# A change to a kernel

A Trainium2 kernel in raw Bass. Each change is traced through the code before it is run; then its result is given, and at the end why.

## The inputs

From the reference program:

~~~python
D_MODEL = 1024
BATCH = 1
SEQ = 256
DEPTH = 1
D_MIX = 512
N_BRANCH = 3
GLA_HEADS = 4
GLA_DK = 64
GLA_DV = 128
GLA_RANK = 16
GLA_TAU = 16.0
GLA_CHUNK = 64
POOL_WINDOWS = (2, 4, 8, 16)
POOL_GROUPS = 4
POOL_GC = D_MIX // POOL_GROUPS
MOBA_HEADS = 8
MOBA_DH = D_MIX // MOBA_HEADS
MOBA_BLOCK = 256
MOBA_TOPK = 3
MOBA_QBLOCK = 128
D_FF = -(-8 * D_MODEL // (3 * 256)) * 256
EPS = 1e-6
NEG = -1e30
IN_SIZES = (GLA_HEADS * GLA_DK, GLA_HEADS * GLA_DK, GLA_HEADS * GLA_DV, GLA_RANK,
            GLA_HEADS * GLA_DV, D_MIX, D_MIX, D_MIX, D_MIX, N_BRANCH * D_MODEL)
D_IN = sum(IN_SIZES)
D_FF_2 = 2816
HEAD_DIM = 64
NSA_HEADS = 8
NSA_KV_GROUPS = 2
NSA_HPG = NSA_HEADS // NSA_KV_GROUPS
CMP_BLOCK = 32
CMP_STRIDE = 16
CMP_HIDDEN = 256
SEL_BLOCK = 64
SEL_TOP_N = 16
SEL_Q_BLOCK = 64
WINDOW = 512
WIN_Q_BLOCK = 128
FOX_HEADS = 8
FOX_Q_BLOCK = 128
MEM_LEN = 256
MEM_HEADS = 4
MEM_HEAD_DIM = D_MODEL // MEM_HEADS
NUM_BUCKETS = 32
MAX_DISTANCE = 128
RMS_EPS = 1e-6
def setup_inputs(seed=0):
    out = dict(first_inputs(seed))
    for name, value in second_inputs(seed + 1).items():
        if name != "x":
            out[name + "_2"] = value
    return out
def setup_inputs(seed=0):
    import zlib
    import numpy as np
    out = dict(_drawn_inputs(seed))
    spreads = {}
    factors = {'gla_b_g': 2.933,
     'ffn1_norm_2': 8.0,
     'mix_norm_2': 8.0,
     'cmp_pos_k_2': 8.0,
     'cmp_pos_v_2': 3.42,
     'mem_q_norm_2': 8.0,
     'mem_kv_norm_2': 8.0,
     'ffn2_norm_2': 23.991,
     'final_norm_2': 8.378}
    for name, (base, spread) in spreads.items():
        noise = np.random.default_rng([zlib.crc32(name.encode()), seed]).standard_normal(out[name].shape)
        drawn = base * np.exp(spread * noise) if base else spread * noise
        out[name] = __import__('jax').numpy.asarray(drawn.astype(out[name].dtype))
    for name, factor in factors.items():
        out[name] = (out[name] * factor).astype(out[name].dtype)
    return out
~~~

## The kernel

This version passes the check below. Parts that the changes do not touch are left out, as marked.

~~~python
from contextlib import ExitStack
import numpy as np
import concourse.bass as bass
from concourse import mybir
F32 = mybir.dt.float32
F32R = mybir.dt.float32r
U8 = mybir.dt.uint8
ALU = mybir.AluOpType
ACT = mybir.ActivationFunctionType
AX = mybir.AxisListType.X
NEG = -1e30
EPS = 1e-6
T = 256
D = 1024
# ... lines 15 to 20 left out
def _cols(*spans):
    return np.concatenate([np.arange(a, b) for a, b in spans])
def weight_chunks():
    out = []
    def add(name, weight, cols, rows):
        out.append((name, weight, cols, rows))
    def halves(name, weight, rows):
        for n in range(2):
            add(f"{name}{n}", weight, _cols((512 * n, 512 * n + 512)), rows)
    def ffn(name, gate, up, down):
        for c in range(11):
            add(f"{name}gu{c}", (gate, up), _cols((256 * c, 256 * c + 256)), D)
        halves(f"{name}dn", down, FF)
    for name, a, b in (("qk", 0, 512), ("g1", 1024, 1040), ("gv", 512, 1024), ("gr", 1040, 1552),
                       ("pu", 1552, 2064), ("mq", 2064, 2576), ("mk", 2576, 3088), ("mv", 3088, 3600)):
        add(name, "w_in", _cols((a, b)), D)
    for n in range(6):
        add(f"gt{n}", "w_in", _cols((3600 + 512 * n, 4112 + 512 * n)), D)
    halves("br0", "w_branch_a", 512)
    halves("br1", "w_branch_b", 512)
    halves("br2", "w_branch_c", 512)
    halves("wo", "w_out", D)
# ... lines 43 to 64 stand in the diff
    return out
def unit_plan():
    units, chunks, at = [], {}, 0
    for name, weight, cols, rows in weight_chunks():
        n = len(cols) * (2 if isinstance(weight, tuple) else 1)
# ... lines 70 to 81 left out
def constants():
# ... lines 83 to 111 left out
    sel = np.zeros((8, 8, 128), f)
    for h in range(8):
        sel[h, h] = -1
    return {"c_cst": c, "c_masks": masks, "c_alibi": alibi, "c_hot": hot, "c_sel": sel.reshape(8, 1024)}
COLS = {}
for _n, _w in (("norm_mix_pre", 8), ("norm_ffn_pre", 8), ("pool_scale", 4), ("gla_b_g", 2), ("ffn1_norm_2", 8),
               ("mix_norm_2", 8), ("mem_q_norm_2", 8), ("mem_kv_norm_2", 8), ("ffn2_norm_2", 8), ("mix_b_forget_2", 1)):
    COLS[_n] = (sum(w for _, w in COLS.values()), _w)
N_COLS = sum(w for _, w in COLS.values())
class Queue:
# ... lines 122 to 128 left out
    def put(self, fn, *after):
# ... lines 130 to 132 left out
        return self.last
    @property
    def last(self):
# ... lines 136 to 168 left out
class Split:
    def __init__(self, hi, lo, first, n):
        self.hi, self.lo, self.first, self.tok = hi, lo, first, [None] * n
    def h(self, k):
        return self.hi[:, self.first + k, :]
    def l(self, k):
        return self.lo[:, self.first + k, :]
def build(nc, io):
    with ExitStack() as ctx:
        def sem(name):
            return ctx.enter_context(nc.semaphore(name))
        P, A, V = Queue(sem("s_pe")), Queue(sem("s_act")), Queue(sem("s_dve"))
        G = Queue(sem("s_pool"))
        SP, AD = DmaQueue(), DmaQueue()
# ... lines 183 to 187 left out
        def at(name, shape, dt, off):
            return nc.alloc_sbuf_tensor_at(name, shape, dt, offset=off)
# ... lines 190 to 197 left out
        x = fixed("x", [128, 2, D])
        hT_hi = fixed("hT_hi", [128, 8, T], F32R)
        hT_lo = fixed("hT_lo", [128, 8, T], F32R)
        cst = fixed("cst", [128, C_ALL])
        cols = fixed("cols", [128, N_COLS])
        row = fixed("row", [128, D])
# ... lines 204 to 209 left out
        rTs = [fixed(f"rT{i}", [128, T]) for i in range(2)]
# ... lines 211 to 214 left out
        class Phase:
            def __init__(self, tag):
                self.tag, self.off = tag, arena
            def new(self, name, shape, dt=F32, off=None):
                size = (int(np.prod(shape[1:])) * (1 if dt == U8 else 4) + 31) // 32 * 32
                o = self.off if off is None else off
                t = at(f"{self.tag}_{name}", shape, dt, o)
                if off is None:
                    self.off += size
                assert max(self.off, o + size) <= limit, (name, self.off - limit)
                return t
# ... lines 226 to 232 left out
        GR, SR = Ring(banks[0:4]), Ring(banks[4:8])
        def load(q, name, out, in_, *after):
            return q.put(sem("l_" + name), cnt, out, in_, *after)
        def bcast(ap, n):
            return bass.AP(tensor=ap.tensor, offset=ap.offset, ap=[[0, 128], [1, n]])
        xin = io["x"].rearrange("a (k p) d -> p (a k) d", p=128)
        t_x = [load(SP, f"x{t}", x[:, t, :], xin[:, t, :]) for t in range(2)]
        t_cst = load(AD, "cst", cst[:, :], io["c_cst"])
        t_cols = load(AD, "cols", cols[:, :], io["cols"])
        def col(name, i):
            return cols[:, COLS[name][0] + i:COLS[name][0] + i + 1]
        units, chunks, _ = unit_plan()
        raw_tok, split_tok, used_tok = {}, {}, {}
        nxt = [0]
        def fetch(u, *after):
            if u < len(units):
                off, k, n, _ = units[u]
                src = bass.AP(tensor=io["wflat"].tensor, offset=off, ap=[[k * n, 128], [1, k * n]])
                raw_tok[u] = SP.put(S_RAW[u % NRAW], cnt, raw[u % NRAW][:, 0:k * n], src, *after)
        for u in range(NRAW):
            fetch(u)
        def split_to(u):
            while nxt[0] <= min(u, len(units) - 1):
                i = nxt[0]
                _, k, n, _ = units[i]
                r, h, l = (b[i % m][:, 0:k * n] for b, m in ((raw, NRAW), (whi, NSPL), (wlo, NSPL)))
                pe = [used_tok[i - NSPL]] if i >= NSPL else []
                ta = A.put(lambda e, r=r, h=h: e.activation(h, r, ACT.Copy), raw_tok[i], *pe)
# ... lines 261 to 264 left out
        tasks = []
        def tick():
            for t in list(tasks):
                if next(t, "end") == "end":
                    tasks.remove(t)
        def drain(*which):
            which = which or tuple(tasks)
            while any(t in tasks for t in which):
                tick()
        def spawn(gen):
            tasks.append(gen)
            return gen
        def gemm_a(name, xs, evac, mid={}):
            ids = chunks[name]
            slots = [GR.get(), GR.get()]
            for j, u in enumerate(ids):
                _, kt, n, k0 = units[u]
                split_to(u + AHEAD)
                if j in mid:
                    mid[j]()
                hi = whi[u % NSPL][:, 0:kt * n].rearrange("p (k n) -> p k n", n=n)
                lo = wlo[u % NSPL][:, 0:kt * n].rearrange("p (k n) -> p k n", n=n)
                toks = [xs.tok[k0 + k] for k in range(kt)] + [split_tok[u]]
                if j == 0:
                    toks += slots[0].free + slots[1].free
                def mm(e, first=j == 0, last=j == len(ids) - 1, kt=kt, n=n, k0=k0, hi=hi, lo=lo):
                    for k in range(kt):
                        for t in range(2):
                            o = slots[t].ap[:, 0:n]
                            xh = xs.h(k0 + k)[:, t * 128:t * 128 + 128]
                            xl = xs.l(k0 + k)[:, t * 128:t * 128 + 128]
                            e.matmul(o, xh, hi[:, k, :], start=first and k == 0, stop=False)
                            e.matmul(o, xh, lo[:, k, :], start=False, stop=False)
                            r = e.matmul(o, xl, hi[:, k, :], start=False, stop=last and k == kt - 1)
                    return r
                tp = used_tok[u] = P.put(mm, *toks)
                tick()
            for t in range(2):
                slots[t].free = evac(t, slots[t].ap, tp)
        def gemm_b(name, xs, evac, mid={}):
            ids = chunks[name]
            n = units[ids[0]][2]
            slots = [GR.get() for _ in range(n // 256)]
            for j, u in enumerate(ids):
                _, kt, n, k0 = units[u]
                split_to(u + AHEAD)
                if j in mid:
                    mid[j]()
                hi = whi[u % NSPL][:, 0:kt * n].rearrange("p (k n) -> p k n", n=n)
                lo = wlo[u % NSPL][:, 0:kt * n].rearrange("p (k n) -> p k n", n=n)
                toks = [xs.tok[k0 + k] for k in range(kt)] + [split_tok[u]]
                if j == 0:
                    for s in slots:
                        toks += s.free
                def mm(e, first=j == 0, last=j == len(ids) - 1, kt=kt, n=n, k0=k0, hi=hi, lo=lo):
                    for f in range(n // 128):
                        o = slots[f // 2].ap[:, 256 * (f % 2):256 * (f % 2) + 256]
                        c = slice(128 * f, 128 * f + 128)
                        for k in range(kt):
                            e.matmul(o, hi[:, k, c], xs.h(k0 + k), start=first and k == 0 and f % 2 == 0,
                                     stop=False, skip_group_check=True)
                            e.matmul(o, lo[:, k, c], xs.h(k0 + k), start=False, stop=False, skip_group_check=True)
                            r = e.matmul(o, hi[:, k, c], xs.l(k0 + k), start=False,
                                         stop=last and k == kt - 1, skip_group_check=True)
                    return r
                tp = used_tok[u] = P.put(mm, *toks)
                tick()
            for i, s in enumerate(slots):
                s.free = evac(i, s.ap, tp)
        def gemm_s(name, xs, evac):
            (u,) = chunks[name]
            _, kt, n, k0 = units[u]
# ... lines 337 to 350 left out
        def to_split(dst, d0, n, src, after, scale=None):
            for f in range(0, n, 2):
                s = SR.get()
                def tr(e, f=f, s=s):
                    for i in range(2):
                        for t in range(2):
                            r = e.transpose(s.ap[:, 256 * i + 128 * t:256 * i + 128 * t + 128],
                                            src(t)[:, 128 * (f + i):128 * (f + i) + 128], ident)
                    return r
                tp = P.put(tr, t_cst, *s.free, *after)
                s.free = [split_psum(dst, d0 + f, s.ap, tp, scale and [scale(f), scale(f + 1)])]
        def split_psum(dst, k, ps, tp, scale=None):
# ... lines 363 to 387 left out
        class Norm:
            def __init__(self, i, name, dst, src):
                self.i, self.name, self.dst, self.src = i, name, dst, src
                self.ss, self.s2, self.r = (stat[:, 8 * i + a:8 * i + b] for a, b in ((0, 4), (4, 6), (6, 8)))
                self.rT = rTs[i % 2]
                self.tok = {}
            def half(self, n, after):
                to_split(self.dst, 4 * n, 4, lambda t: self.src[:, t, 512 * n:512 * n + 512], after,
                         lambda f: col(self.name, 4 * n + f))
            def squares(self, n, after):
                for t in range(2):
                    a = A.put(lambda e, t=t: e.activation(
                        junk[:, :], self.src[:, t, 512 * n:512 * n + 512], ACT.Square,
                        accum_out=self.ss[:, 2 * n + t:2 * n + t + 1]), *after, *junk_tok)
                    junk_tok[:] = [a]
                self.tok[n] = a
            def root(self):
                t = V.put(lambda e: e.tensor_tensor(self.s2, self.ss[:, 0:2], self.ss[:, 2:4], ALU.add),
                          self.tok[0], self.tok[1])
                self.tr = rstd(self.r, self.s2, 2, 1.0 / D, t)
            def across(self):
                for t in range(2):
                    a = V.put(lambda e, t=t: e.tensor_scalar(diag[:, t, :], ident, self.r[:, t:t + 1], None, ALU.mult),
                              self.tr, t_cst, *diag_free)
                s = SR.get()
                def mm(e):
                    for t in range(2):
                        r = e.matmul(s.ap[:, 128 * t:128 * t + 128], ones[:, :], diag[:, t, :], start=True, stop=True)
                    return r
                tp = P.put(mm, a, t_ones, *s.free)
                diag_free[:] = [tp]
                self.trT = V.put(lambda e: e.tensor_copy(self.rT[:, :], s.ap[:, 0:T]), tp, V.last)
                s.free = [self.trT]
            def rest(self, wait=2):
                self.root()
                for _ in range(wait):
                    yield
                self.across()
            def wide(self, p=128, n=2):
                return self.rT[0:p, :].unsqueeze(1).to_broadcast([p, n, T])
        def everything():
            return [q.last for q in (P, A, V, G) if q.n]
        def residual_rms(name, xs, fb, w_tok, x_tok, nrm, mid={}):
            ss, s2, r = small(4), small(2), small(2)
            tok = {}
# ... lines 433 to 455 left out
        def residual(name, xs, factor, x_tok, nrm, mid={}):
            out = [None, None]
            def rest(n, toks, last):
                if not last:
                    yield
                nrm.half(n, toks)
                nrm.squares(n, toks)
                if last:
                    yield from nrm.rest()
# ... lines 465 to 473 left out
            drain()
            return list(out), rest(1, list(out), True) if nrm else None
        hT = Split(hT_hi, hT_lo, 0, 8)
        def start(gen):
            spawn(gen)
            tick()
        def ffn(tag, nrm, mid, finish):
# ... lines 481 to 488 left out
            here = everything()
# ... lines 490 to 500 left out
            for c in range(11):
                tok = {}
# ... lines 503 to 512 left out
            return finish(f"{tag}dn", hid, fb, {10: drain})
# ... lines 514 to 520 left out
        def attention(Pb, PT, score, bias, value, after, vtok, out, prior=(), order=(0, 2, 4, 6, 1, 3, 5, 7)):
# ... lines 522 to 621 left out
        nm1 = Norm(0, "norm_mix_pre", hT, x)
        for n in range(2):
            nm1.half(n, t_x)
        for n in range(2):
            nm1.squares(n, t_x)
        spawn(nm1.rest(2))
        done = {}
# ... lines 629 to 635 left out
        br = Split(br_hi, br_lo, 0, 8)
        brc = Split(hT_hi, hT_lo, 0, 4)
        first = {}
        def gla():
# ... lines 640 to 645 left out
            tp = P.put(lg, first["g1"], t_wg2, *s2.free)
            for f in range(2):
                z = s2.ap[:, 256 * f:256 * f + 256]
                ta = A.put(lambda e, f=f, z=z: e.activation(lab[:, f, :], z, ACT.Abs, bias=col("gla_b_g", f)), tp, t_cols)
# ... lines 650 to 654 left out
            ta = A.put(lambda e: e.activation(lab[:, :, :], lab[:, :, :], ACT.Exp, scale=-1.0), ta)
            ta = A.put(lambda e: e.activation(lab[:, :, :], lab[:, :, :], ACT.Ln, bias=1.0), ta)
# ... lines 657 to 663 left out
            for pr in range(2):
                b = bcum[:, pr, :]
                for i, m in enumerate(MASKS):
                    bv = b.rearrange("p (n c) -> p n c", c=2 * m)
                    ev = lE[:, i, :].rearrange("p (n c) -> p n c", c=2 * m)
                    nb = T // (2 * m)
# ... lines 670 to 686 left out
                ta = A.put(lambda e: e.activation(lE[:, :, :], lE[:, :, :], ACT.Exp, scale=1.0 / 16), tv)
                yield
                for dst, src in ((lQ, gqk[:, pr, :]), (lK, gqk[:, 2 + pr, :])):
                    wide = src.unsqueeze(1).to_broadcast([128, 8, T])
# ... lines 691 to 695 left out
                for par in range(2):
                    pa = slice(64 * par, 64 * par + 64)
                    h = 2 * pr + par
                    for j in range(2):
                        for half in range(2):
                            s = SR.get()
                            def lv(e, s=s, pa=pa, j=j, half=half, pr=pr):
                                for i in range(4):
                                    l = 4 * half + i
# ... lines 705 to 708 left out
                            tp = P.put(lv, tq, *s.free)
                            for i in range(4):
                                tv = V.put(lambda e, s=s, i=i, j=j, h=h, half=half: e.copy_predicated(
                                    acc[:, j, h, :], msk[:, 4 * half + i, :], s.ap[:, 128 * i:128 * i + 128]), tp, tz, t_msk, tv)
# ... lines 713 to 715 left out
                    tp = P.put(lambda e, s=s, pa=pa: e.matmul(s.ap[:, 0:128], lK[pa, 7, 0:128], lQ[pa, 7, 128:256],
                                                              start=True, stop=True), tq, *s.free)
                    tv = A.put(lambda e, s=s, h=h: e.activation(acc[:, 2, h, :], s.ap[:, 0:128], ACT.Copy), tp, tz)
# ... lines 719 to 721 left out
            ends = [A.last, V.last]
            yield
            for j in range(2):
# ... lines 725 to 732 left out
                tp = P.put(ov, *ends, done["gv"], *s.free)
                ss = small(4)
                for h in range(4):
                    ta = A.put(lambda e, s=s, h=h, j=j, ss=ss: e.activation(
# ... lines 737 to 747 left out
            to_split(br, 0, 4, lambda t: gr[:, t, :], [tv])
            done["gla"] = [A.last, V.last, P.last]
        def pool():
# ... lines 751 to 772 left out
            for g in range(0, 4, 2):
# ... lines 774 to 778 left out
                tp = P.put(pm, t, t_wpl, *s.free)
                s.free = [split_psum(br, 4 + g, s.ap, tp, [col("pool_scale", g), col("pool_scale", g + 1)])]
            done["pool"] = [P.last]
        def moba():
            t_alibi = load(SP, "alibi", alibi[:, :], io["c_alibi"], *done["gla"])
            for _ in range(3):
# ... lines 785 to 796 left out
            yield from attention(Pb, PT, score, bias, lambda h, k: mv[:, k, 64 * h:64 * h + 64],
                                 [done["mq"], done["mk"], t_alibi], [done["mv"]], out, done["gla"])
        gemm_b("qk", hT, evac_gqk)
        def evac_tm(key, out, nrm):
            def evac(t, ps, tp):
                o = out[:, t, :]
                done[key] = A.put(lambda e: e.activation(o, ps[:, 0:o.shape[-1]], ACT.Identity, scale=nrm.r[:, t:t + 1]),
                                  tp, nrm.tr)
                return [done[key]]
            return evac
# ... lines 807 to 809 left out
        gemm_s("g1", hT, evac_g1)
        gemm_a("gv", hT, evac_tm("gv", gv, nm1))
        t_gla = spawn(gla())
        tgr = []
        def evac_gr(t, ps, tp):
            a = A.put(lambda e: e.activation(gr[:, t, :], ps[:, :], ACT.Silu, scale=nm1.r[:, t:t + 1]), tp, nm1.tr)
# ... lines 816 to 819 left out
        gemm_a("gr", hT, evac_gr)
# ... lines 821 to 827 left out
        def keep_b(key, out, nrm, scale=1.0):
            def evac(i, ps, tp):
                p2 = ps[:, :].rearrange("p (i t) -> p i t", i=2)
                done[key] = V.put(lambda e: e.scalar_tensor_tensor(
                    out=out[:, 2 * i:2 * i + 2, :], in0=p2, scalar=scale, in1=nrm.wide(), op0=ALU.mult, op1=ALU.mult),
                    tp, nrm.trT)
                return [done[key]]
            return evac
        gemm_b("pu", hT, evac_pu)
        spawn(pool())
        gemm_b("mq", hT, keep_b("mq", mq, nm1, 0.125))
        gemm_b("mk", hT, keep_b("mk", mk, nm1))
        gemm_a("mv", hT, evac_tm("mv", mv, nm1))
        t_moba = None
        gtok = {}
        for n in range(6):
            def evac(t, ps, tp, n=n):
                gtok[n, t] = A.put(lambda e: e.activation(gates[:, t, 512 * n:512 * n + 512], ps[:, :], ACT.Sigmoid,
                                                           scale=nm1.r[:, t:t + 1]), tp, nm1.tr)
                return [gtok[n, t]]
            gemm_a(f"gt{n}", hT, evac)
            if t_moba is None and not any(q is t_gla for q in tasks):
                t_moba = spawn(moba())
        drain()
        if t_moba is None:
            t_moba = spawn(moba())
            drain()
        mt = {}
        def branch(i, xs, k0):
            sub = Split(xs.hi, xs.lo, xs.first + k0, 4)
            sub.tok = xs.tok[k0:k0 + 4]
            for n in range(2):
# ... lines 860 to 871 left out
                gemm_a(f"br{i}{n}", sub, evac)
        branch(0, br, 0)
        to_split(brc, 0, 4, lambda t: yc[:, t, :], [done["yc"]])
        branch(1, br, 4)
        branch(2, brc, 0)
        to_split(br, 0, 8, lambda t: mixed[:, t, :], [mt[t, n] for t in range(2) for n in range(2)])
        A.wait(everything())
        nm_f0 = Norm(1, "norm_ffn_pre", hT, x)
        x_tok = residual_rms("wo", br, fb1, t_row, t_x, nm_f0)
        nm_f1 = Norm(2, "ffn1_norm_2", hT, x)
        def fin0(name, hid, fb, mid):
            t_row2 = load(SP, "row2", row[:, :], bcast(io["norm_ffn_post"], D), *x_tok)
            return residual_rms(name, hid, fb, t_row2, x_tok, nm_f1, mid)
        x_tok = ffn("f0", nm_f0, {}, fin0)
        nm_m2 = Norm(3, "mix_norm_2", hT, x)
# ... lines 887 to 907 stand in the diff
        otmp = m2.new("otmp", [128, 8, 64], off=r_off)
        w2k = m2.new("w2k", [128, 2, 128])
        w2v = m2.new("w2v", [128, 2, 64])
        gel = [m2.new(f"gel{i}", [128, 2, 30]) for i in range(2)]
        Pc = m2.new("Pc", [128, 8, 16], off=m2.off)
        ps_nat = m2.new("pos", [128, 2, 128])
        posT = m2.new("posT", [128, 2, 16])
        kcT = m2.new("kcT", [128, 32])
        vc = m2.new("vc", [128, 2, 64])
        gf = m2.new("gf", [128, 2, 32])
        gfT = m2.new("gfT", [128, T])
        onsa, ofox = m2.new("onsa", [128, 2, 512]), m2.new("ofox", [128, 2, 512])
        fx = m2.new("fx", [128, 3, 256], off=m2.off)
# ... lines 921 to 928 stand in the diff
        lp = [load(SP, f"pos{i}", ps_nat[0:16, i, :], io[n].rearrange("a (i r) d -> (a i) (r d)", r=2), *early)
              for i, n in enumerate(("cmp_pos_k_2", "cmp_pos_v_2"))]
        t_hot = load(SP, "hot", hot[0:33, :], io["c_hot"], *early)
        t_tbl = load(SP, "tbl", tbl[0:32, :], io["rel_bias_table_2"], *early)
# ... lines 933 to 939 stand in the diff
            s0 = SR.get()
            tp = P.put(lambda e: e.matmul(s0.ap[0:8, :], tbl[0:33, :], hot[0:33, :], start=True, stop=True),
                       t_hot, t_tbl, tz, *s0.free)
            tv = V.put(lambda e: e.tensor_copy(Xr[0:8, :], s0.ap[0:8, :]), tp)
            s0.free = [tv]
            td = load(SP, "scr", scr, Xr[0:8, :], tv)
            td = load(SP, "wide", wide, bcast(scr, 4096), td)
            done["rel"] = []
            for qb in range(2):
# ... lines 949 to 951 left out
                done["rel"].append(load(SP, f"rel{qb}", dst, src, td))
            s = SR.get()
            def tr(e):
                for i in range(2):
                    r = e.transpose(s.ap[:, 16 * i:16 * i + 16], ps_nat[0:16, i, :], ident[0:16, 0:16])
                return r
# ... lines 958 to 963 stand in the diff
                src = io[n].rearrange("a (i p) h -> p (a i) h", p=128)
                for j in range(0, 16, 4):
                    lw[i].append(load(SP, f"w1{i}{j}", w1[i][:, j:j + 4, :], src[:, j:j + 4, :], *here))
                    yield
        spawn(rel_bias())
        spawn(load_w1())
        def evac_kv(i, ps, tp):
            p2 = ps[:, :].rearrange("p (i t) -> p i t", i=2)
            tp = V.put(lambda e: e.tensor_tensor(p2, p2, nm_m2.wide(), ALU.mult), tp, nm_m2.trT)
            for g in range(2):
                for half in range(2):
                    pa = slice(64 * half, 64 * half + 64)
                    src = ps[pa, 256 * g + half:256 * g + 256:2].rearrange("p (c j) -> p j c", j=8)
                    for top_half in range(2):
# ... lines 978 to 980 left out
                        t = V.put(lambda e, o=o, sv=sv, pt=pt: e.tensor_tensor(o, sv, pt, ALU.add), tp, done["posT"], *here)
# ... lines 982 to 988 left out
        def nsa():
            for i in range(2):
                s = SR.get()
                def c1(e, s=s, i=i):
                    for f in range(2):
                        for j in range(16):
                            r = e.matmul(s.ap[:, 32 * f:32 * f + 30], w1[i][:, j, 128 * f:128 * f + 128],
                                         R[i][:, j, :, :].rearrange("p g c -> p (g c)"), start=j == 0, stop=j == 15)
                    return r
                tp = P.put(c1, done["R", i], *lw[i], *s.free)
                ta = A.put(lambda e, s=s, i=i: e.activation(
# ... lines 1000 to 1012 left out
            tp = P.put(c2, ta, *l2, *s.free)
# ... lines 1014 to 1020 left out
            for qb in range(2):
# ... lines 1022 to 1032 left out
                tp = P.put(sc, tk, done["qn"], *ss[0].free, *ss[1].free)
# ... lines 1034 to 1042 left out
                tr = V.put(lambda e, co=co, rec=rec, qb=qb: e.tensor_tensor(co, rec, gf[:, qb, 8:16], ALU.mult), tr, done["gf"])
# ... lines 1044 to 1046 left out
                sl = [SR.get(), SR.get()]
                def tr8(e, sl=sl, n=n):
                    for h in range(8):
                        r = e.transpose(sl[h // 4].ap[0:n, 128 * (h % 4):128 * (h % 4) + 128], Pc[:, h, 0:n], ident)
                    return r
# ... lines 1052 to 1058 stand in the diff
                s = SR.get()
                def pv(e, s=s, n=n):
                    for h in range(8):
                        r = e.matmul(s.ap[:, 64 * h:64 * h + 64], PcT[0:n, h, :], vc[0:n, h // 4, :], start=True, stop=True)
                    return r
                tp = P.put(pv, tc, tk, *s.free)
                o = onsa[:, qb, :].rearrange("p (h d) -> p h d", h=8)
# ... lines 1066 to 1071 stand in the diff
                    pa, ti = tile_of(h)
                    return e.matmul(ps, qn[pa, ti, 128 * qb:128 * qb + 128], ksw[pa, w, 0:L], start=True, stop=True)
                def out(qb, ps, rec, after, w=w):
                    co = small(8)
                    o = onsa[:, qb, :].rearrange("p (h d) -> p h d", h=8)
                    t = V.put(lambda e: e.tensor_tensor(co, rec, gf[:, qb, 16 + 8 * w:24 + 8 * w], ALU.mult), *after, done["gf"])
                    a = V.put(lambda e: e.tensor_tensor(otmp[:, :, :], ps, spread(co, 64), ALU.mult), t)
                    done["onsa", qb] = V.put(lambda e: e.tensor_tensor(o, o, otmp[:, :, :], ALU.add), a, done["onsa", qb])
                    return [a]
# ... lines 1081 to 1087 stand in the diff
            bf = cols[0:8, COLS["mix_b_forget_2"][0]:COLS["mix_b_forget_2"][0] + 1]
            z = gfT[0:8, :]
            ta = A.put(lambda e: e.activation(fx[0:8, 0, :], z, ACT.Abs, bias=bf), done["gfT"], t_cols, *done["rel"])
            tv = V.put(lambda e: e.tensor_scalar(fx[0:8, 1, :], z, bf, 0.0, ALU.add, ALU.min), ta, t_cols)
            ta = A.put(lambda e: e.activation(fx[0:8, 0, :], fx[0:8, 0, :], ACT.Exp, scale=-1.0), ta)
            ta = A.put(lambda e: e.activation(fx[0:8, 0, :], fx[0:8, 0, :], ACT.Ln, bias=1.0), ta)
            tv = V.put(lambda e: e.tensor_tensor(fx[0:8, 1, :], fx[0:8, 1, :], fx[0:8, 0, :], ALU.subtract), ta, tv)
            to = V.put(lambda e: e.memset(fx[0:8, 0, :], 1.0), tv)
            tc = V.put(lambda e: e.tensor_tensor_scan(fx[0:8, 2, :], fx[0:8, 0, :], fx[0:8, 1, :], 0.0,
                                                      ALU.mult, ALU.add), tv, to)
            yield
            def score(e, ps, h, qb, L):
                pa = slice(64 * (h % 2), 64 * (h % 2) + 64)
                e.matmul(ps, qf[pa, h // 2, 128 * qb:128 * qb + 128], kf[pa, h // 2, 0:L], start=True, stop=False)
                return e.matmul(ps, sel[0:8, h, :], fx[0:8, 2, 0:L], start=False, stop=True)
            def bias(qb, h):
                o, L = (0, 128) if qb == 0 else (128, 256)
                return cst[:, C_CM + o:C_CM + o + L]
            def out(qb, ps, rec, after):
                o = ofox[:, qb, :].rearrange("p (h d) -> p h d", h=8)
# ... lines 1108 to 1118 stand in the diff
        def gf_tokens():
            yield
            s = SR.get()
            def tr(e):
                for t in range(2):
                    r = e.transpose(s.ap[:, 32 * t:32 * t + 32], gfT[0:32, 128 * t:128 * t + 128], ident[0:32, 0:32])
                return r
            tp = P.put(tr, done["gfT"], *s.free)
            done["gf"] = A.put(lambda e: e.activation(gf[:, :, :], s.ap[:, 0:64].rearrange("p (t c) -> p t c", t=2),
                                                      ACT.Sigmoid), tp)
# ... lines 1129 to 1134 stand in the diff
            done["ksw"] = V.put(lambda e: e.tensor_tensor(ksw[:, :, :], p2, nm_m2.wide(), ALU.mult), tp, nm_m2.trT)
# ... lines 1136 to 1150 stand in the diff
                ggt[n, t] = A.put(lambda e: e.activation(gg[:, t, 512 * n:512 * n + 512], ps[:, :], ACT.Sigmoid,
# ... lines 1152 to 1170 stand in the diff
                              *yt.get(("f", t), []))
                    yt[t, n] = V.put(lambda e: e.tensor_tensor(yy, yy, ytmp[:, t, :], ALU.add), a, yt[t, n])
# ... lines 1173 to 1216 stand in the diff
                mx, sums, rec[qb] = small(2), small(2), small(2)
                s = SR.get()
                def sc(e, s=s, qb=qb):
                    for i in range(2):
                        for k in range(2):
                            f = 2 * (2 * g + i) + k
                            r = e.matmul(s.ap[:, 256 * i:256 * i + 256], cqT[:, f, 128 * qb:128 * qb + 128], ckT[:, f, :],
                                         start=k == 0, stop=k == 1)
                    return r
                tp = P.put(sc, done["cqT", g], done["ckT"], *s.free)
# ... lines 1227 to 1229 left out
                for i in range(2):
                    te[qb] = A.put(lambda e, p2=p2, i=i, qb=qb, mx=mx, sums=sums: e.activation(
# ... lines 1232 to 1235 left out
            for qb in range(2):
# ... lines 1237 to 1242 left out
                tp = P.put(tr4, te[qb], *s.free)
# ... lines 1244 to 1246 left out
                else:
                    tc[qb] = A.put(lambda e, o=o, p4=p4: e.activation(o, p4, ACT.Copy), tp)
                s.free = [tc[qb]]
            yield
            for qb in range(2):
                s = SR.get()
                def pv(e, s=s, qb=qb):
                    for i in range(2):
                        h = 2 * g + i
                        for k in range(2):
                            r = e.matmul(s.ap[:, 256 * i:256 * i + 256], cPT[:, qb, 2 * h + k, :],
                                         cv[:, k, 256 * h:256 * h + 256], start=k == 0, stop=k == 1)
                    return r
                tp = P.put(pv, tc[qb], done["cv"], *s.free)
                o = co[:, qb, 512 * g:512 * g + 512].rearrange("p (i d) -> p i d", i=2)
                r, tr = rec[qb]
                tv[qb] = V.put(lambda e, s=s, o=o, r=r: e.tensor_tensor(
                    o, s.ap[:, :].rearrange("p (i d) -> p i d", i=2), spread(r, 256), ALU.mult), tp, tr)
                s.free = [tv[qb]]
# ... lines 1266 to 1272 stand in the diff
            if g:
                drain(*[t for t in tasks if t is not heads])
                tick()
        x_tok, left = residual("co", oT, 1.0, x_tok, nm_f2, {2: drain})
        t_row3 = load(SP, "row3", row[:, :], bcast(io["final_norm_2"], D), *early)
        ph = Phase("end")
        xe = ph.new("xe", [128, 2, D])
        es, e2, er = small(4), small(2), small(2)
        etok = {}
        def last_sums(n, toks):
            for t in range(2):
                etok[n] = A.put(lambda e, t=t: e.activation(
# ... lines 1285 to 1287 left out
        def fin2(name, hid, fb, mid):
# ... lines 1289 to 1292 left out
            for n in range(2):
# ... lines 1294 to 1298 left out
                gemm_a(f"{name}{n}", hid, evac, mid if n == 0 else {})
                if n == 0:
                    spawn(first_half(list(out)))
            last_sums(1, out)
            return out
        x_tok = ffn("f2", nm_f2, {2: lambda: start(left)}, fin2)
        t = V.put(lambda e: e.tensor_tensor(e2, es[:, 0:2], es[:, 2:4], ALU.add), etok[0], etok[1])
        tr = rstd(er, e2, 2, 1.0 / D, t)
        oo = io["out"].rearrange("a (k p) d -> p (a k) d", p=128)
        V.wait([P.last])
        for t in range(2):
# ... lines 1310 to 1312 left out
            t_out = SP.put(s_out, cnt, oo[:, t, :], xe[:, t, :], tv)
# ... lines 1314 to 1316 left out
        def _(eng):
            SP.run(eng)
            eng.wait_ge(s_out, t_out[1])
        @block.scalar
        def _(eng):
            AD.run(eng)
            A.run(eng)
        @block.vector
        def _(eng):
            V.run(eng)
        @block.tensor
        def _(eng):
            P.run(eng)
        @block.gpsimd
        def _(eng):
            G.run(eng)
_RAW = ["x", "gla_w_g2", "pool_w", "gla_norm", "norm_mix_post", "norm_ffn_post", "mem_2", "rel_bias_table_2",
        "cmp_pos_k_2", "cmp_pos_v_2", "cmp_k_w1_2", "cmp_k_w2_2", "cmp_v_w1_2", "cmp_v_w2_2", "final_norm_2"]
def lay_out(inputs):
# ... lines 1336 to 1338 left out
    for name, weight, cols, rows in weight_chunks():
        ws = weight if isinstance(weight, tuple) else (weight,)
        w = np.concatenate([np.asarray(inputs[n])[0][:, cols] for n in ws], 1)
        for u in chunks[name]:
            off, k, n, k0 = units[u]
            part = w[128 * k0:128 * (k0 + k)].reshape(k, 128, n).transpose(1, 0, 2)
            flat[off:off + 128 * k * n] = part.reshape(-1)
    arrays["wflat"] = flat
    cols = np.zeros((128, N_COLS), np.float32)
    for name, (c, w) in COLS.items():
# ... lines 1349 to 1351 left out
        else:
            cols[:, c:c + w] = v.reshape(w, 128).T
# ... lines 1354 to 1356 left out
def kernel(**inputs):
    import concourse.bacc as bacc
    from concourse.bass_utils import run_bass_kernel_spmd
    nc = bacc.Bacc("TRN2", target_bir_lowering=False, num_devices=1)
    arrays = {f"in_{n}": a for n, a in lay_out(inputs).items()}
    io = {n[3:]: nc.dram_tensor(n, a.shape, mybir.dt.from_np(a.dtype), kind="ExternalInput").ap()
          for n, a in arrays.items()}
    io["out"] = nc.dram_tensor("out", (1, T, D), F32, kind="ExternalOutput").ap()
    build(nc, io)
    r = run_bass_kernel_spmd(nc, [arrays], core_ids=[0])
    return r.results[0]["out"]
~~~

## The check

Each version is built for the chip and then run in the instruction-level simulator with its race detector on. The run must end, and the outputs must be finite and agree with the reference within bounds. A version can fail by a data race, a semaphore race, a deadlock, NaN or inf, wrong values, a read of memory that it has not written, or a refusal by the build. The simulator fills memory that was never written with NaN and refuses most reads of bytes that still belong to an earlier tile.

## Change 1, to the kernel above

~~~diff
--- before.py
+++ after.py
@@ -43,22 +43,22 @@
     ffn("f0", "ffn_w_gate", "ffn_w_up", "ffn_w_down")
     ffn("f1", "ffn1_w_gate_2", "ffn1_w_up_2", "ffn1_w_down_2")
     w = "mix_w_in_2"
+    add("qf", w, _cols((1304, 1816)), D)
+    add("kf", w, _cols((1816, 2328)), D)
+    add("vf", w, _cols((2328, 2840)), D)
+    add("gf", w, _cols((2840, 2848), (1280, 1304)), D)
     add("kv", w, _cols((512, 576), (512, 576), (576, 640), (576, 640),
                        (640, 704), (640, 704), (704, 768), (704, 768)), D)
-    add("gf", w, _cols((2840, 2848), (1280, 1304)), D)
     add("qn", w, _cols(*[(64 * (4 * g + i), 64 * (4 * g + i) + 64) for i in range(4) for g in range(2)]), D)
     add("ksw", w, _cols((768, 896), (1024, 1152)), D)
     add("vsw", w, _cols((896, 1024), (1152, 1280)), D)
-    add("qf", w, _cols((1304, 1816)), D)
-    add("kf", w, _cols((1816, 2328)), D)
-    add("vf", w, _cols((2328, 2840)), D)
     for n in range(4):
         add(f"gg{n}", w, _cols((2848 + 512 * n, 3360 + 512 * n)), D)
-    halves("up0", "w_up_nsa_2", 512)
-    halves("up1", "w_up_fox_2", 512)
-    halves("mo", "mix_w_out_2", D)
     for n in range(4):
         add(f"mkv{n}", "mem_w_kv_2", _cols((512 * n, 512 * n + 512)), D)
+    halves("up1", "w_up_fox_2", 512)
+    halves("up0", "w_up_nsa_2", 512)
+    halves("mo", "mix_w_out_2", D)
     halves("cq", "mem_w_q_2", D)
     halves("co", "mem_w_o_2", D)
     ffn("f2", "ffn2_w_gate_2", "ffn2_w_up_2", "ffn2_w_down_2")
@@ -887,21 +887,25 @@
         early = everything()
         x_tok, left = ffn("f1", nm_f1, {}, lambda name, hid, fb, mid: residual(name, hid, 0.5, x_tok, nm_m2, mid))
         m2 = Phase("m2")
-        w1_off = m2.off
+        ck_off = m2.off
+        qf, kf = m2.new("qf", [128, 4, T]), m2.new("kf", [128, 4, T])
+        vf = m2.new("vf", [128, 2, 512])
+        sel = m2.new("sel", [128, 8, 128])
+        ckT = m2.new("ckT", [128, 8, T], off=ck_off)
+        cv = m2.new("cv", [128, 2, D], off=ck_off + 8192)
+        memx = m2.new("memx", [128, 2, D], off=m2.off)
         Pb2 = m2.new("Pb", [128, 8, T])
         PT2 = m2.new("PT", [128, 16, 128])
+        w1_off = m2.off
+        w1 = [m2.new(f"w1{i}", [128, 16, 256], off=w1_off + 16384 * i) for i in range(2)]
         y2 = m2.new("y", [128, 2, D])
         ytmp = m2.new("ytmp", [128, 2, 512])
-        m2.new("pad", [128, 1024])
-        w1 = [m2.new(f"w1{i}", [128, 16, 256], off=w1_off + 16384 * i) for i in range(2)]
+        PcT = m2.new("PcT", [128, 8, 128])
+        gg = m2.new("gg", [128, 2, 2048])
         u_hi, u_lo = m2.new("u_hi", [128, 8, T], F32R), m2.new("u_lo", [128, 8, T], F32R)
-        gg_off = m2.off
-        gg = m2.new("gg", [128, 2, 2048])
         qn = m2.new("qn", [128, 4, T])
         ksw = m2.new("ksw", [128, 2, T])
         vsw = m2.new("vsw", [128, 2, 256])
-        qf, kf = m2.new("qf", [128, 4, T]), m2.new("kf", [128, 4, T])
-        vf = m2.new("vf", [128, 2, 512])
         rel = m2.new("rel", [128, 8 * 384])
         r_off = m2.off
         R = [m2.new(f"R{i}", [128, 16, 2, 15]) for i in range(2)]
@@ -921,8 +925,6 @@
         hot = m2.new("hot", [128, 512])
         tbl = m2.new("tbl", [128, 8])
         Xr = m2.new("Xr", [128, 512])
-        sel = m2.new("sel", [128, 8, 128])
-        PcT = m2.new("PcT", [128, 8, 128], off=w1_off + 24576)
         scr = nc.dram_tensor("scratch", [8, 512], F32).ap()
         wide = nc.dram_tensor("wide", [128, 4096], F32).ap()
         here = everything()
@@ -933,7 +935,6 @@
         l2 = [load(SP, f"w2k{i}", w2k[:, :, 64 * i:64 * i + 64], io["cmp_k_w2_2"].rearrange("a (k p) d -> p (a k) d", p=128),
                    *early) for i in range(2)]
         l2.append(load(SP, "w2v", w2v[:, :, :], io["cmp_v_w2_2"].rearrange("a (k p) d -> p (a k) d", p=128)))
-        t_sel = load(SP, "sel", sel[0:8, :, :], io["c_sel"].rearrange("k (h i) -> k h i", h=8))
         tz = V.put(lambda e: e.memset(tbl[32:33, :], NEG))
         def rel_bias():
             yield
@@ -958,6 +959,18 @@
             tp = P.put(tr, *lp, *s.free)
             done["posT"] = V.put(lambda e: e.tensor_copy(posT[:, :, :], s.ap[:, 0:32].rearrange("p (i r) -> p i r", i=2)), tp)
             s.free = [done["posT"]]
+        mT = Split(u_hi, u_lo, 0, 8)
+        t_mem = load(SP, "mem", memx[:, :, :], io["mem_2"].rearrange("a (k p) d -> p (a k) d", p=128), *here)
+        t_sel = load(SP, "sel", sel[0:8, :, :], io["c_sel"].rearrange("k (h i) -> k h i", h=8), *here)
+        nm_mk = Norm(4, "mem_kv_norm_2", mT, memx)
+        def memory():
+            for _ in range(4):
+                yield
+            for n in range(2):
+                nm_mk.half(n, [t_mem])
+                nm_mk.squares(n, [t_mem])
+                yield
+            yield from nm_mk.rest()
         lw = [[], []]
         def load_w1():
             for i, n in enumerate(("cmp_k_w1_2", "cmp_v_w1_2")):
@@ -1052,7 +1065,7 @@
                 tp = P.put(tr8, te, *sl[0].free, *sl[1].free)
                 for i in range(2):
                     tc = V.put(lambda e, i=i, sl=sl, n=n: e.tensor_copy(
-                        PcT[0:n, 4 * i:4 * i + 4, :], sl[i].ap[0:n, :].rearrange("p (h t) -> p h t", h=4)), tp, done["w1_read"])
+                        PcT[0:n, 4 * i:4 * i + 4, :], sl[i].ap[0:n, :].rearrange("p (h t) -> p h t", h=4)), tp)
                     sl[i].free = [tc]
                 tco = tp
                 yield
@@ -1066,6 +1079,8 @@
                 done["onsa", qb] = V.put(lambda e, o=o, s=s, co=co: e.tensor_tensor(
                     o, s.ap[:, :].rearrange("p (h d) -> p h d", h=8), spread(co, 64), ALU.mult), tp, tr)
                 s.free = [done["onsa", qb]]
+                yield
+            while t_fox in tasks:
                 yield
             for w in range(2):
                 def score(e, ps, h, qb, L, w=w):
@@ -1081,7 +1096,6 @@
                 yield from attention(Pb2, PT2, score, bound_rel,
                                       lambda h, k, w=w: vsw[:, k, 128 * w + 64 * (h // 4):128 * w + 64 * (h // 4) + 64],
                                       [done["qn"], done["ksw"], *done["rel"]], [done["vsw"]], out, [P.last], range(8))
-            to_split(us, 0, 4, lambda t: onsa[:, t, :], [done["onsa", 0], done["onsa", 1]])
         us = Split(u_hi, u_lo, 0, 8)
         yT = Split(u_hi, u_lo, 0, 8)
         def fox():
@@ -1108,11 +1122,12 @@
                 done["ofox"] = V.put(lambda e: e.tensor_tensor(o, ps, spread(rec, 64), ALU.mult), *after)
                 return [done["ofox"]]
             yield from attention(Pb2, PT2, score, bias, lambda h, k: vf[:, k, 64 * h:64 * h + 64],
-                                 [done["qf"], done["kf"], tc, t_sel], [done["vf"]], out, [P.last])
-            to_split(us, 4, 4, lambda t: ofox[:, t, :], [done["ofox"]])
-        gemm_b("kv", hT, evac_kv, {2: lambda: start(left)})
+                                 [done["qf"], done["kf"], tc, t_sel], [done["vf"]], out, [P.last, A.last])
+        gemm_b("qf", hT, keep_b("qf", qf, nm_m2, 0.125), {2: lambda: start(left)})
         for q in (A, V):
             q.wait(here)
+        gemm_b("kf", hT, keep_b("kf", kf, nm_m2))
+        gemm_a("vf", hT, evac_tm("vf", vf, nm_m2))
         def evac_gf(ps, tp):
             done["gfT"] = V.put(lambda e: e.tensor_tensor(gfT[0:32, :], ps, nm_m2.rT[0:32, :], ALU.mult), tp, nm_m2.trT)
             return [done["gfT"]]
@@ -1129,6 +1144,9 @@
             s.free = [done["gf"]]
         gemm_s("gf", hT, evac_gf)
         spawn(gf_tokens())
+        spawn(memory())
+        t_fox = spawn(fox())
+        gemm_b("kv", hT, evac_kv)
         gemm_b("qn", hT, keep_b("qn", qn, nm_m2, 0.125))
         def evac_ksw(i, ps, tp):
             p2 = ps[:, :].rearrange("p (i t) -> p i t", i=2)
@@ -1136,15 +1154,7 @@
             return [done["ksw"]]
         gemm_b("ksw", hT, evac_ksw)
         gemm_a("vsw", hT, evac_tm("vsw", vsw, nm_m2))
-        def both():
-            g = nsa()
-            yield from g
-            yield from fox()
-        done["w1_read"] = P.last
-        spawn(both())
-        gemm_b("qf", hT, keep_b("qf", qf, nm_m2, 0.125))
-        gemm_b("kf", hT, keep_b("kf", kf, nm_m2))
-        gemm_a("vf", hT, evac_tm("vf", vf, nm_m2))
+        t_nsa = spawn(nsa())
         ggt = {}
         for n in range(4):
             def evac(t, ps, tp, n=n):
@@ -1152,19 +1162,27 @@
                                                           scale=nm_m2.r[:, t:t + 1]), tp, nm_m2.tr)
                 return [ggt[n, t]]
             gemm_a(f"gg{n}", hT, evac)
-        drain()
+        drain(t_fox)
+        for n in range(2):
+            gemm_b(f"mkv{n}", mT, keep_b("ckT", ckT[:, 4 * n:4 * n + 4, :], nm_mk))
+        for n in range(2):
+            gemm_a(f"mkv{2 + n}", mT, evac_tm("cv", cv[:, :, 512 * n:512 * n + 512], nm_mk))
+        to_split(us, 0, 4, lambda t: ofox[:, t, :], [done["ofox"]])
         yt = {}
         def y_first():
             yield
             to_split(yT, 0, 4, lambda t: y2[:, t, 0:512], [yt[0, 0], yt[1, 0]])
-        for i in range(2):
-            sub = Split(u_hi, u_lo, 4 * i, 4)
-            sub.tok = us.tok[4 * i:4 * i + 4]
+        for i in (1, 0):
+            sub = Split(u_hi, u_lo, 4 * (1 - i), 4)
+            if i == 0:
+                drain(t_nsa)
+                to_split(us, 4, 4, lambda t: onsa[:, t, :], [done["onsa", 0], done["onsa", 1]])
+            sub.tok = us.tok[4 * (1 - i):4 * (1 - i) + 4]
             for n in range(2):
                 def evac(t, ps, tp, n=n, i=i):
                     gsl = gg[:, t, 1024 * i + 512 * n:1024 * i + 512 * n + 512]
                     yy = y2[:, t, 512 * n:512 * n + 512]
-                    if i == 0:
+                    if i == 1:
                         yt[t, n] = V.put(lambda e: e.tensor_tensor(yy, ps[:, :], gsl, ALU.mult), tp, ggt[2 * i + n, t])
                         return [yt[t, n]]
                     a = V.put(lambda e: e.tensor_tensor(ytmp[:, t, :], ps[:, :], gsl, ALU.mult), tp, ggt[2 * i + n, t],
@@ -1173,44 +1191,26 @@
                     yt["f", t] = [yt[t, n]]
                     return [a]
                 gemm_a(f"up{i}{n}", sub, evac)
-                if (i, n) == (1, 0):
+                if (i, n) == (0, 0):
                     spawn(y_first())
         drain()
         cm = Phase("cm")
-        mT_hi, mT_lo = cm.new("mT_hi", [128, 8, T], F32R), cm.new("mT_lo", [128, 8, T], F32R)
+        cm.new("memory", [128, 4, D])
+        oT_hi, oT_lo = cm.new("oT_hi", [128, 8, T], F32R), cm.new("oT_lo", [128, 8, T], F32R)
         cm.new("past_y", [128, 2, D])
-        memx = cm.new("memx", [128, 2, D])
-        ckT = cm.new("ckT", [128, 8, T])
-        cv = cm.new("cv", [128, 2, D])
         cqT = cm.new("cqT", [128, 8, T])
         cP = cm.new("cP", [128, 2, 4, T])
         cPT = cm.new("cPT", [128, 2, 8, 128])
         co = cm.new("co", [128, 2, D])
-        mT = Split(mT_hi, mT_lo, 0, 8)
-        oT = Split(mT_hi, mT_lo, 0, 8)
+        oT = Split(oT_hi, oT_lo, 0, 8)
         here = everything()
-        t_mem = load(SP, "mem", memx[:, :, :], io["mem_2"].rearrange("a (k p) d -> p (a k) d", p=128), *here)
-        nm_mk = Norm(4, "mem_kv_norm_2", mT, memx)
         nm_cq = Norm(5, "mem_q_norm_2", hT, x)
         nm_f2 = Norm(6, "ffn2_norm_2", hT, x)
-        def memory():
-            for _ in range(3):
-                yield
-            for n in range(2):
-                nm_mk.half(n, [t_mem])
-                nm_mk.squares(n, [t_mem])
-                yield
-            yield from nm_mk.rest()
         def y_second():
             to_split(yT, 4, 4, lambda t: y2[:, t, 512:1024], [yt[0, 1], yt[1, 1]])
-            spawn(memory())
         x_tok, left = residual("mo", yT, 1.0, x_tok, nm_cq, {2: y_second})
         for q in (A, V):
             q.wait(here)
-        for n in range(2):
-            gemm_b(f"mkv{n}", mT, keep_b("ckT", ckT[:, 4 * n:4 * n + 4, :], nm_mk), {1: lambda: start(left)} if n == 0 else {})
-        for n in range(2):
-            gemm_a(f"mkv{2 + n}", mT, evac_tm("cv", cv[:, :, 512 * n:512 * n + 512], nm_mk))
         def mem_heads(g):
             rec, te, tc, tv = [None, None], [None, None], [None, None], [None, None]
             for qb in range(2):
@@ -1266,7 +1266,8 @@
             yield
             to_split(oT, 4 * g, 4, lambda t: co[:, t, 512 * g:512 * g + 512], tv)
         for g in range(2):
-            gemm_b(f"cq{g}", hT, keep_b("cqT", cqT[:, 4 * g:4 * g + 4, :], nm_cq, 1.0 / 16))
+            gemm_b(f"cq{g}", hT, keep_b("cqT", cqT[:, 4 * g:4 * g + 4, :], nm_cq, 1.0 / 16),
+                   {} if g else {2: lambda: start(left)})
             done["cqT", g] = done["cqT"]
             heads = mem_heads(g)
             spawn(heads)
~~~

### Trace

1. Hunks in order.
   - Weight order: `qf, kf, vf, gf` now precede `kv`; `mkv` precedes `up1, up0, mo`.
   - Phase `m2`: `qf, kf, vf, sel` lead; `ckT, cv` alias them; `memx` aliases `Pb`; `w1` aliases `y, ytmp, PcT, gg`.
   - The old `sel` and `PcT` allocations go.
   - `t_sel` moves and gains `*here`.
   - `mT`, `t_mem`, `nm_mk` and `memory()` move into `m2`, with four leading yields.
   - The `PcT` copy loses `done["w1_read"]`.
   - `nsa` yields while `t_fox` is a task; its final split leaves.
   - `fox` attention takes `[P.last, A.last]`; its split leaves.
   - `qf` carries `{2: start(left)}`, then come `kf, vf, gf`, three spawns, and `kv`.
   - `both()` goes; `t_nsa` is spawned before `gg`.
   - After `gg`: `drain(t_fox)`, `mkv`, split of `ofox`, `up1`, `drain(t_nsa)`, `up0`.
   - Phase `cm`: 16 KiB is reserved for memory, and `oT` gets its own place.
   - `cq0` now starts `left`.

2. Weight order against use. Use is `qf, kf, vf, gf, kv, qn, ksw, vsw, gg0..3, mkv0..3, up10, up11, up00, up01, mo, cq, co, f2`. The chunk list has the same order, with `halves("up1")` before `halves("up0")`. The unit ring is consumed in order. Closed.

3. Byte map of `m2` per partition, from its base: `qf` 0..4096, `kf` ..8192, `vf` ..12288, `sel` ..16384. `ckT` is 0..8192 and `cv` 8192..16384. `memx` is placed with `off=m2.off`, so it covers 16384..24576 and does not advance `m2.off`. The next allocation, `Pb2`, is [128, 8, 256] F32, also 16384..24576. `PT2` ends at 32768. `w1` covers 32768..65536; inside it lie `y2` ..40960, `ytmp` ..45056, `PcT` ..49152, and `gg` ..65536. `u_hi, u_lo` end at 81920. The total against `limit` cannot be formed from the printed lines.

4. Is `qf` written too early, since `q.wait(here)` follows its gemm? The evacuation waits `tp` of `qf`, behind every `f1dn` matmul on the PE, where matmuls complete in order. The f1 temporaries are in omitted lines, so whether ACT used those bytes last is not visible. `trT` exists in time: `start(left)` at j=2 runs `half(1)`, `squares(1)` and `root`, the tick ending j=2 takes the second yield, and the tick ending j=3 runs `across`. `evac` follows. No fault is visible.

5. Do `gg` and `y2` overwrite unread `w1`? `c1` reads `w1[i]` in `nsa`, spawned before `gg0`. The `gg0` evacuation waits the `tp` of its last unit. With three ticks before that unit's `P.put` (four units of kt=2, as `mid` index 10 in the 22-tile `dn` suggests), `c1` for i=1 must be issued within three steps. Lines 1000 to 1012 are left out, so the number of yields is unseen; nothing printed shows a fault. `PcT` is copied after `tr8`, behind both `c1` calls on the PE. The removed `w1_read` token was taken before `c1` and protected less than `tp` does. Closed for `PcT`.

6. Can `memx` and `Pb2` be live together? Three printed sequences decide it:

   `spawn(gf_tokens())`, `spawn(memory())`, `t_fox = spawn(fox())`.

   `spawn` only appends, and no tick falls between these calls. Each later `tick()` advances every task once, `memory` before `fox`. Count ticks from the `kv` gemm:
   - Tick 1: `memory` takes yield 1 of `for _ in range(4): yield`. `fox` runs its forget-gate chain to its single `yield`, just after `tc`. The diff ends its hunk at `def fox():` and the listing resumes at `bf = ...`, so no earlier yield exists.
   - Tick 2: `memory` takes yield 2. `fox` defines its helpers and enters `yield from attention(Pb2, PT2, ...)`, evaluating `[P.last, A.last]` here.
   - Ticks 3 and 4: `memory` takes yields 3 and 4.
   - Tick 5: `memory` issues `half(0)` and `squares(0)`, the first reads of `memx`.
   - Tick 6: `half(1)` and `squares(1)`, the last reads.

   So the `P.last` and `A.last` given to attention at tick 2 come before every reader of `memx`. They cannot order the `Pb2` writes after those reads.

7. Does something else hold the writes back? The other tokens passed are `done["qf"]`, `done["kf"]`, `tc`, `t_sel` and `done["vf"]`. None is `t_mem`, and none waits for its semaphore. `t_mem` is an SP DMA waiting only `*here`; the first to wait for it are the transposes and squares of tick 5. `t_sel` is a separate, later DMA with its own semaphore. The Trainium skill's DMA page says completion is not FIFO per issuing engine, so `t_sel` arriving does not prove that all of `t_mem` has landed. The attention body (inside lines 522 to 621) is left out, so its first `Pb` write cannot be quoted. Even a late first write has no token for the `memx` readers in the printed list.

8. Direction of the conflict. If attention fills `Pb2` at ticks 2 to 4, two things follow. The `memx` DMA write and the engine's `Pb2` write both touch 16384..24576. The tick 5 transposes then wait `t_mem`, `t_cst` and slot tokens and may read attention scores instead of memory rows. Slot tokens might by chance order that read after a write, giving wrong values. This is a conflict on SBUF bytes, followed to a failure.

9. Remaining aliases. `ckT` and `cv` are written after `drain(t_fox)`, on the `tp` of `mkv` matmuls behind all of fox's PE reads of `qf, kf, vf, sel`: closed. `mT` shares `u_hi/u_lo` with `us`; the `ofox` split waits PE transposes queued after the `mkv` matmuls: closed. `rTs`: `nm_mk` (4) uses `rT0`, `nm_m2` (3) uses `rT1`, so `wide()` of each survives until its last use: closed. `memory` needs nine ticks, and `kv, qn, ksw, vsw, gg` supply them before `mkv`: closed.

10. Phase `cm`: 16384 bytes reserved match `ckT` and `cv`; `oT` takes 16384..32768 over dead `Pb2` and `PT2`; `past_y` at 32768 matches `y2`. `nsa` waits for `t_fox` to leave `tasks`, and `drain(t_fox)` ticks until it does, so no build-time loop hangs. Closed.

11. Weighing. The fault met first is in steps 6 to 8: `fox` enters attention three ticks before `memory` first reads `memx`, with both tiles on the same bytes and no token between them. The expected report is a data race between the `memx` load, or its readers, and the `Pb2` writes. Wrong values come second, since the detector is on. The margin for error is the unseen attention body and step 5's yields.

Verdict before the run: it fails with a data race (chance of passing: 10 in 100).

### Result

The version failed with a data race.

~~~text
RaceCondition: Single-core race (core 0)
READ(m2_memx_130) without proper synchronization with prior op WRITE(m2_Pb_131) which is Activation instruction #405, but this READ is only synchronized with Activation instructions through #403.
Prior Instruction I-1904 : ACT Activation wait:S[s_dve]>=640 out=[dt.float32@m2_Pb_131_set:[[2048, 128], [1, 128]], dt.float32@sm_67_set+210:[[384, 128], [1, 1]]] in=[dt.float32@m2_Pb_131_set:[[2048, 128], [1, 128]], dt.float32@sm_67_set+226:[[384, 128], [1, 1]], 1, 0] func=ActivationFunctionType.Exp  update:S[s_act]++1
Current Instruction I-9173 :  PE Matmult wait:S[l_mem]>=16 out=[dt.float32@ps4_set:[[512, 128], [1, 128]]] in=[dt.float32@cst_64_set:[[833, 128], [1, 128]], dt.float32@m2_memx_130_set:[[2048, 128], [1, 128]]] start_tensor_calc=True stop_tensor_calc=True is_transpose=True tile_size=(128, 128) tile_position=(0, 0) 
~~~

## Trying a fix

Step 6 found this fault. The PE transpose I-9173 reads `m2_memx_130` at tick 5, while Activation #405 (I-1904, Exp) wrote `m2_Pb_131`; the read is synchronized only through #403. Both `memx` reading ticks must precede the `[P.last, A.last]` evaluated at tick 2, so the four leading yields must go.

~~~diff
--- before.py
+++ after.py
@@ -965,6 +965,4 @@
         nm_mk = Norm(4, "mem_kv_norm_2", mT, memx)
         def memory():
-            for _ in range(4):
-                yield
             for n in range(2):
                 nm_mk.half(n, [t_mem])
~~~

`memory` stands before `fox` in `tasks`, so ticks 1 and 2 issue every `memx` transpose and square before `fox` evaluates `[P.last, A.last]`. Those readers wait `t_mem`, so the tokens also cover the load, provided the unseen attention body applies them to its first `Pb2` write. `t_mem` waits only `*here`, so an earlier PE wait closes no cycle. The remaining risk is a race hidden so far, such as `gg` over `w1` of step 5. Chance of passing: 80 in 100.

The patched version passed the check.

The run confirms that the deleted yields end the race; the patched version was not run on a chip. This is a cure: `fox` takes its tokens after the last `memx` reader is issued. "so the four leading yields must go" is too strong: `memory` could be spawned before `kf`, or `fox` held back. Given up is the pause, so PE waits on `t_mem` ahead of most `kv` matmuls. The forecast assumed that attention applies its tokens to its first `Pb2` write. Those lines are left out, so the pass supports this but the text cannot quote it.

## Why change 1 failed

The rule comes from the code: the new owner's first writes to a shared buffer must be ordered after the old owner's last readers. Here `P.last` and `A.last`, passed to attention, name only what is issued when they are evaluated. Before the change, `memx` had its own bytes in phase `cm`, after `drain()`.

A chip would be harmed (not run): the Trainium skill's architecture overview calls unsynced concurrent access a real hazard, and the transposes could read attention data.

The trace in hindsight. Step 6 decided it, by counting yields. Steps 3, 7 and 8 supplied the shared bytes, the missing token for the readers and the direction.

Step 8 depended on when the omitted attention body first writes `Pb`, and the message settles that a write comes before the read. The load against `Pb2`, which it also named, was not reported; in the patched version the readers wait for `t_mem`. Steps 4 and 5 leaned on left-out lines. The patched version keeps those layouts, which clears them in the simulator only.

To carry over. When a change lays one cooperative task's buffer over another's, count both tasks' yields and check where a `P.last` or `A.last` token is evaluated: it covers only readers already issued then.
